# A change to a kernel

A Trainium2 kernel in Tile for eight cores. Each change is traced through the code before it is run; then its result is given, and at the end why.

## The inputs

From the reference program:

~~~python
D_MODEL = 1024
BATCH = 1
SEQ = 256
DEPTH = 2
HEAD_DIM = 64
H_A = 4
H_B = 4
H_C = 8
D_MIX = (H_A + H_B + H_C) * HEAD_DIM
IDX_HEADS = 8
IDX_DIM = 64
TOPK_MAX = 256
DILATIONS = ((128, 1), (512, 4), (2048, 16))
Q_BLOCK = 128
D_FF = 2816
N_MOD = 9
IN_COLS = 3 * D_MIX + IDX_HEADS * IDX_DIM + IDX_DIM + IDX_HEADS
EPS = 1e-6
kernel_name = 'hybrid_dsa_stickbreak_dilated_macaron_adaln'
_drawn_inputs = setup_float32
def setup_float32(seed: int = 0) -> dict:
    key = jax.random.key(0)
    ks = jax.random.split(key, 24)
    f32 = jnp.float32
    L, D = DEPTH, D_MODEL
    def nrm(k, shape, scale):
        return jax.random.normal(k, shape, f32) * scale
    def gain(k, shape):
        return 1.0 + 0.05 * jax.random.normal(k, shape, f32)
    return {
        'x': nrm(ks[0], (BATCH, SEQ, D), 1.0),
        'c': nrm(ks[1], (BATCH, D), 1.0),
        'w_ada': nrm(ks[2], (L, D, N_MOD * D), 0.5 * D ** -0.5),
        'b_ada': nrm(ks[3], (L, N_MOD * D), 0.02),
        'norm_ffn1': gain(ks[4], (L, D)),
        'w_gate1': nrm(ks[5], (L, D, D_FF), D ** -0.5),
        'w_up1': nrm(ks[6], (L, D, D_FF), D ** -0.5),
        'w_down1': nrm(ks[7], (L, D_FF, D), D_FF ** -0.5),
        'norm_mix': gain(ks[8], (L, D)),
        'w_in': nrm(ks[9], (L, D, IN_COLS), D ** -0.5),
        'qn_a': gain(ks[10], (L, HEAD_DIM)),
        'kn_a': gain(ks[11], (L, HEAD_DIM)),
        'qn_c': gain(ks[12], (L, HEAD_DIM)),
        'kn_c': gain(ks[13], (L, HEAD_DIM)),
        'g_out': gain(ks[14], (L, D_MIX)),
        'w_out': nrm(ks[15], (L, D_MIX, D), D_MIX ** -0.5),
        'norm_ffn2': gain(ks[16], (L, D)),
        'w_gate2': nrm(ks[17], (L, D, D_FF), D ** -0.5),
        'w_up2': nrm(ks[18], (L, D, D_FF), D ** -0.5),
        'w_down2': nrm(ks[19], (L, D_FF, D), D_FF ** -0.5),
    }
def setup_float32(seed=0):
    import zlib
    import numpy as np
    out = dict(_drawn_inputs(seed))
    spreads = {}
    factors = {'norm_ffn1': 3.479,
     'qn_a': 6.543,
     'kn_a': 7.548,
     'qn_c': 5.5,
     'kn_c': 6.939,
     'norm_ffn2': 4.286}
    for name, (base, spread) in spreads.items():
        noise = np.random.default_rng([zlib.crc32(name.encode()), seed]).standard_normal(out[name].shape)
        drawn = base * np.exp(spread * noise) if base else spread * noise
        out[name] = jnp.asarray(drawn.astype(out[name].dtype))
    for name, factor in factors.items():
        out[name] = (out[name] * factor).astype(out[name].dtype)
    return out
def setup_inputs():
    return {k: jnp.asarray(v).astype(jnp.bfloat16) for k, v in setup_float32(0).items()}
~~~

## The kernel

This version passes the check below. Parts that the changes do not touch are left out, as marked.

~~~python
import contextlib
import numpy as np
import concourse.bass as bass
from concourse import mybir
BF = mybir.dt.bfloat16
H16 = mybir.dt.float16
F32 = mybir.dt.float32
I32 = mybir.dt.int32
ALU = mybir.AluOpType
ACT = mybir.ActivationFunctionType
AX = mybir.AxisListType
# ... lines 12 to 17 stand in the diff
    return {
        "x": (None, None, CORES),
# ... lines 20 to 32 left out
def _consts():
# ... lines 34 to 53 left out
    bc = np.zeros((8, 128, 384), np.float32)
# ... lines 55 to 77 left out
def _body(tc, ins, out):
    nc = tc.nc
    pid = nc.partition_id()
    hf = pid % 2
    hd = pid // 2
    cn = {k: nc.inline_tensor(v, name="c_" + k) for k, v in _consts().items()}
    with contextlib.ExitStack() as es:
        pool = es.enter_context(tc.sbuf_pool(name="sb", bufs=1))
        rot = es.enter_context(tc.sbuf_pool(name="rot", bufs=1))
        ps = es.enter_context(tc.psum_pool(name="ps", bufs=1))
        def mm_tile(shape, dt=F32, name="mm"):
            return ps.tile(shape, dt, name=name, tag="mm", bufs=6)
        def sm_tile(shape, dt=F32, name="sm"):
            return ps.tile(shape, dt, name=name, tag="sm", bufs=2)
        def tmp(shape, dt, name, bufs=1):
# ... lines 93 to 184 stand in the diff
        blk = load_const("blk", [128, 2], cn["blk"][:, :], F32)
        hmask = load_const("hmask", [128, 2], cn["hmask"][bass.ds(pid, 1)].rearrange("o p f -> (o p) f"), F32)
        idxmask = load_const("idxmask", [128, 256], cn["idxmask"][bass.ds(hf, 1)].rearrange("o p f -> (o p) f"), F32)
# ... lines 188 to 194 stand in the diff
        nc.vector.memset(phalf[:], -0.5)
        gsc = pool.tile([128, 3], F32, name="gsc")
        nc.vector.memset(gsc[:], 0.5)
# ... lines 198 to 218 stand in the diff
                inc = cc.remote_dma_broadcast_einops(dst, src, remote_sem=recv, **kw)
                cc.wait_inc(recv, inc, acquire=[dst])
        def gather(dst, src, stream):
# ... lines 222 to 224 left out
        md = {l: pool.tile([128, 9], F32, name=f"md{l}") for l in range(2)}
        gain = {l: pool.tile([128, 3], F32, name=f"gain{l}") for l in range(2)}
        gates = {l: pool.tile([128, 3], F32, name=f"gate{l}") for l in range(2)}
        def mods_send(l, ms, name):
            nm = len(ms)
            p = sm_tile([128, nm, 8], name="pm" + name)
            for i, m in enumerate(ms):
                for b in range(8):
                    mm(p[:, i, b:b + 1], lhsT=ada[l][:, m * 1024 + b * 128:m * 1024 + b * 128 + 128], rhs=cond[:], start=True, stop=True)
            ms_ = pool.tile([128, 8, nm], F32, name="ms" + name)
            nc.scalar.copy(ms_[:], p[:].rearrange("p m b -> p b m"))
            mr = pool.tile([128, 8, nm], F32, name="mr" + name)
            a2a(mr[:], ms_[:], "M")
            return mr
        def mods_recv(l, mr, nm, name, spans):
            red = pool.tile([128, nm], F32, name="red" + name)
            nc.vector.tensor_reduce(out=red[:], in_=mr[:].rearrange("p r m -> p m r"), axis=AX.X, op=ALU.add)
            o = 0
            for a, b in spans:
                nc.vector.tensor_add(md[l][:, a:b], red[:, o:o + b - a], colt[:, l * 9 + a:l * 9 + b])
                o += b - a
# ... lines 246 to 254 stand in the diff
            nc.tensor.transpose(xp[:, h * 128:(h + 1) * 128], x0[:, h, :], identb[:])
        for h in range(2):
            nc.vector.tensor_copy(xT[h][:], xp[:, h * 128:(h + 1) * 128])
        PW = 132
        def x_first(l, s, h):
            pay = tmp([128, PW], H16, "pay", 4)
            sq = tmp([128, 128], F32, "sq", 2)
            nc.scalar.activation(sq[:], xT[h][:], ACT.Square)
            nc.vector.tensor_scalar(out=pay[:, 0:128], in0=xT[h][:], scalar1=gain[l][:, s:s + 1], scalar2=None, op0=ALU.mult)
            if s == 0:
                nc.vector.tensor_copy(pay[:, 128:130], md[l][:, 0:4:3])
            else:
                nc.vector.tensor_copy(pay[:, 128:130], md[l][:, 3 * s:3 * s + 1].to_broadcast([128, 2]))
            return pay, sq
        def x_send(ctx, h, rcv):
            pay, sq = ctx
            st = sm_tile([128, 1], name="st")
            mm(st[:], lhsT=sq[:], rhs=cst[:], start=True, stop=True)
            nc.vector.tensor_scalar(out=pay[:, 130:132].bitcast(F32), in0=st[:], scalar1=EPS / 8, scalar2=None, op0=ALU.add)
            gather(rcv[:, h].bitcast(I32), pay[:].bitcast(I32), "AB"[h])
        def new_rcv(l, s):
# ... lines 276 to 282 stand in the diff
            rb = [None, None]
            def r_first(h):
                ms = tmp([128, 1], F32, "msf", 2)
                nc.vector.tensor_reduce(out=ms[:], in_=rcv[:, h, :, 130:132].bitcast(F32).rearrange("p k c -> p c k"), axis=AX.X, op=ALU.add)
# ... lines 287 to 292 stand in the diff
                first = None
                for q, w in enumerate((wg, wu)):
                    for j in range(8):
                        x = mm(p[0:n, q, :], lhsT=w[:, j, o:o + n], rhs=rcv[:, h, j, 0:129], start=(j == 0), stop=(j == 7))
                        first = first or x
                if rc is not None:
                    rp = sm_tile([128, 128], name="rp")
                    mm(rp[:], lhsT=rc[:].to_broadcast([128, 128]), rhs=identf[:], start=True, stop=True)
                    rb[h] = tmp([128, 128], F32, "rbf", 2)
                    nc.scalar.copy(rb[h][:], rp[:])
# ... lines 303 to 315 stand in the diff
                    for r in range(8):
                        mm(p[r // 4][:, r % 4, :], lhsT=d[0:n, b, r * 128:(r + 1) * 128], rhs=hid[h][0:n, b, :],
# ... lines 318 to 324 left out
            def finish(h, rs):
# ... lines 326 to 336 left out
                nl, ns, nr = nxt
                box = []
                def a():
# ... lines 340 to 343 left out
                    box.append(x_first(nl, ns, h))
                def b():
# ... lines 346 to 364 stand in the diff
                post()
            fA[0]()
            fB = finish(1, down(1))
            fA[1]()
            return fB
        brow = {}
        def bias_row(l, rcv, part):
            ti, th = win[l]
            if part == 0:
                brow[l] = pool.tile([1, 1160], H16, name=f"brow{l}", tag="brow")
            w, o, n, d0 = ((ti, 0, 512, 0), (ti, 512, 136, 512), (th, 0, 512, 648))[part]
            p = mm_tile([1, 512], name="pb")
# ... lines 377 to 383 stand in the diff
            rbq = tmp([128, 256], F32, "rbq")
            rrow_q = rrow[:, bass.ds(hf * 128, 128)]
            hs = (slice(0, 128), slice(128, 256))
            bias_row(l, rcv, 0)
            br = brow[l]
            def own(j):
                return rm[:, bass.ds(hf, 1), j, 0:128].rearrange("p o t -> p (o t)")
            def stats(h):
                ms[h] = tmp([128, 1], F32, "ms", 2)
                nc.vector.tensor_reduce(out=ms[h][:], in_=rm[:, h, :, 130:132].bitcast(F32).rearrange("p k c -> p c k"), axis=AX.X, op=ALU.add)
                rc[h] = tmp([128, 1], F32, "rc", 2)
# ... lines 395 to 399 left out
            def spread(h):
                rp = sm_tile([128, 256], name="rp2")
                mm(rp[0:1, 128:256], lhsT=rinv[h][:], rhs=identf[:], start=True, stop=False, skip_group_check=True)
                mm(rp[:, 0:128], lhsT=rc[h][:].to_broadcast([128, 128]), rhs=identf[:], start=True, stop=True, skip_group_check=True)
                nc.scalar.copy(rrow[:, hs[h]], rp[0:1, 128:256])
                nc.scalar.copy(rbq[:, hs[h]], rp[:, 0:128])
# ... lines 406 to 413 stand in the diff
            def proj_v(h):
                for j in range(8):
                    mm(pv[:, h, :], lhsT=rm[:, h, j, 0:128], rhs=th[:, j, 256:448], start=(h == 0 and j == 0), stop=False, skip_group_check=True)
            def rank1(dst, lhsT, rhs):
                mm(dst, lhsT=lhsT, rhs=rhs, start=False, stop=True, skip_group_check=True)
            KK = tmp([128, 256], H16, "KK")
            ki2 = tmp([128, 256], H16, "ki2")
            Q1 = tmp([128, 256], H16, "Q1")
            K1 = tmp([128, 256], H16, "K1")
            V = tmp([128, 2, 192], H16, "V")
            def evac_kk(h):
                nc.vector.tensor_mul(KK[:, hs[h]], pkk[:, hs[h]], rbq[:, hs[h]])
# ... lines 426 to 434 stand in the diff
                nv = tmp([128, 4], F32, "nv", 2)
                nc.vector.tensor_scalar(out=nv[:], in0=pn[:], scalar1=1.0 / 64, scalar2=e2[h][:], op0=ALU.mult, op1=ALU.add)
                nr = tmp([128, 4], F32, "nr", 2)
                nc.gpsimd.tensor_tensor(out=nr[:], in0=nv[:], in1=phalf[:, 0:4], op=ALU.pow)
                return nr
            def norm2(h, nr):
                nk2 = tmp([128, 4, 64], F32, "nk2", 2)
                nc.scalar.copy(nk2[:], nr[:].unsqueeze(2).to_broadcast([128, 4, 64]))
                pnb = sm_tile([128, 2, 128], name="pnb")
                for q in range(2):
                    mm(pnb[:, q, :], lhsT=nk2[:, 2 * q:2 * q + 2, :].rearrange("p a b -> p (a b)"), rhs=identf[:], start=True, stop=True)
                nb = tmp([128, 2, 128], F32, "nb", 2)
# ... lines 447 to 460 stand in the diff
            pv = mm_tile([128, 2, 192], name="pv")
            proj_v(0)
            rank1(pkk[:, hs[0]], br[:, 512:640], rrow[:, hs[0]])
            for q in range(2):
# ... lines 465 to 507 stand in the diff
                for g in range(2):
                    for q in range(2):
                        ksrc = (ki2 if q == 0 else KK)[64 * q:64 * q + 64, :]
# ... lines 511 to 521 stand in the diff
                    m8 = tmp([128, 8], F32, "m8", 2)
                    nc.vector.max(out=m8[:], in_=wk[:])
                    yield m8
# ... lines 525 to 530 left out
            def step(n):
                r = None
# ... lines 533 to 582 stand in the diff
            pc = tmp([128, 384], H16, "pc")
            dg = tmp([128, 3, 128], H16, "dg")
            QB = ((0, 128), (128, 256))
# ... lines 586 to 605 stand in the diff
            nc.vector.tensor_tensor_reduce(out=la2[:], in0=pa[:], in1=mb[:], scale=-1.0, scalar=3.0e38, op0=ALU.add, op1=ALU.min, accum_out=mx[:, 2:3])
            pct = mm_tile([128, 3, 128], name="pct")
# ... lines 608 to 619 stand in the diff
            nc.scalar.activation(pac[:], la2[:], ACT.Exp, bias=mx[:, 2:3], scale=-1.0, accum_out=lsum[:, 2:3])
            nc.vector.reciprocal(rls[:, 2:3], lsum[:, 2:3])
            nc.vector.tensor_scalar(out=dg[:, 2, :], in0=ident16[:], scalar1=rls[:, 2:3], scalar2=None, op0=ALU.mult)
# ... lines 623 to 628 left out
            for b in range(2):
                mm(pocq[:, 1, :], lhsT=ptc[:, 1 + b, :], rhs=V[:, b, 128:192], start=(b == 0), stop=(b == 1))
# ... lines 631 to 638 stand in the diff
            for h in range(2):
                nc.scalar.activation(sqo[:], pocq[:, h, :], ACT.Square, scale=512.0 ** -0.5, accum_out=sto[:, h:h + 1])
# ... lines 641 to 661 left out
            ro = tmp([128, 6], F32, "ro")
            warm(4)
            pyc = mm_tile([128, 2, 128], name="pyc")
            pyb = mm_tile([128, 2, 128], name="pyb")
            for h in range(2):
                for k in range(8):
                    mm(pyc[:, h, :], lhsT=oc[0:64, k, hs[h]], rhs=wo[l][0:64, k, :], start=(k == 0), stop=(k == 7))
                    if k % 2 == 0:
                        mm(pyb[:, h, :], lhsT=oc[64:128, k + h, 0:128], rhs=wo[l][64:128, 4 + k // 2, :], start=(k == 0), stop=(k == 6))
            nc.vector.tensor_reduce(out=so[:, 0:4], in_=oc[:, :, 256:264].bitcast(F32).rearrange("p k c -> p c k"), axis=AX.X, op=ALU.add)
# ... lines 672 to 687 stand in the diff
                for g in range(2):
                    mm(pyt[h][:], lhsT=y3[h][:, g, :], rhs=ident16[:], start=(g == 0), stop=False)
# ... lines 690 to 699 stand in the diff
        rcv = new_rcv(0, 0)
        ctx = [x_first(0, 0, h) for h in range(2)]
        for h in range(2):
            x_send(ctx[h], h, rcv)
        warm(5)
        fin = pool.tile([128, 2, 8, 128], BF, name="fin")
# ... lines 706 to 756 stand in the diff
~~~

## The check

Each version is built for the chip and then run in the instruction-level simulator with its race detector on. The run must end, and the outputs must be finite and agree with the reference within bounds. A version can fail by a data race, a semaphore race, a deadlock, NaN or inf, wrong values, a read of memory that it has not written, or a refusal by the build. The simulator fills memory that was never written with NaN and refuses most reads of bytes that still belong to an earlier tile. Tile gives a tile its slot at its first write; tiles of one tag take their slots in the order in which the code first writes them, while other ready work may be reordered; a deadlock over slots is found when the kernel is built.

## Change 1, to the kernel above

~~~diff
--- before.py
+++ after.py
@@ -12,6 +12,7 @@
 GROUPS = [list(range(8))]
 CORES = ("core_a", "core_b", "hbm")
 NEG = -1.0e30
+DEPTH = 4
 EPS = 1e-6
 MB = [(0, 128), (128, 128), (256, 96)]
 def input_shard_spec():
@@ -93,92 +94,99 @@
             return rot.tile(shape, dt, name=name, tag=name, bufs=bufs)
         def mm(*a, **k):
             return nc.tensor.matmul(*a, **k)
-        paced = []
         SYNC = mybir.DependencyInfo(mybir.DependencyClass.Sync, mybir.DependencyReason.DATA)
-        def gate(after):
-            paced.append(after)
-        def dma(dst, src, depth=2):
+        chain = []
+        todo = []
+        def start(dst, src, after=None):
             i = nc.sync.dma_start(out=dst, in_=src)
-            if depth and len(paced) >= depth:
-                tc.add_manual_dep(i.ins, paced[-depth].ins.name, SYNC, reason="pace")
-            if depth:
-                paced.append(i)
-            return i
+            if after is not None:
+                tc.add_manual_dep(i.ins, after.ins.name, SYNC, reason="gate")
+            if len(chain) >= DEPTH:
+                tc.add_manual_dep(i.ins, chain[-DEPTH].ins.name, SYNC, reason="pace")
+            chain.append(i)
+        def dma(dst, src):
+            todo.append((dst, src))
+        def issue(n=None, after=None):
+            n = len(todo) if n is None else n
+            for dst, src in todo[:n]:
+                start(dst, src, after)
+            del todo[:n]
         rows = pool.tile([64, 128], BF, name="rows")
         nc.vector.memset(rows[:], 0.0)
         ada = {0: pool.tile([128, 9216], BF, name="ada0", tag="ada"), 1: None}
-        def load_ada(l, m0, m1, depth=2):
-            dma(ada[l][:, m0 * 1024:m1 * 1024], ins["w_ada"][l][:, m0 * 1024:m1 * 1024], depth)
+        def load_ada(l, m0, m1):
+            dma(ada[l][:, m0 * 1024:m1 * 1024], ins["w_ada"][l][:, m0 * 1024:m1 * 1024])
         def load_const(name, shape, src, dt):
             t = pool.tile(shape, dt, name=name)
             dma(t[:], src)
             return t
-        nc.scalar.dma_start(out=rows[24:25, :], in_=ins["c"][:, :])
-        load_ada(0, 0, 2, 3)
+        crow = pool.tile([1, 128], BF, name="crow")
+        nc.scalar.dma_start(out=crow[:], in_=ins["c"][:, :])
+        load_ada(0, 0, 1)
+        load_ada(0, 1, 2)
+        load_ada(0, 3, 4)
+        x0 = pool.tile([128, 2, 128], BF, name="x0")
+        dma(x0[:], ins["x"][0].rearrange("(h p) f -> p h f", p=128))
+        issue()
+        scr = pool.tile([128, 1], F32, name="scr")
+        scr2 = pool.tile([128, 1], F32, name="scr2")
+        nc.vector.memset(scr[:], 0.0)
+        one = pool.tile([1, 1], BF, name="one")
+        nc.vector.memset(one[:], 1.0)
+        def table(fn):
+            nc.scalar.activation(scr2[:], scr[:], fn)
+        table(ACT.Silu)
         identf = pool.tile([128, 128], F32, name="identf")
         nc.scalar.dma_start(out=identf[:], in_=cn["identf"][:, :])
-        load_ada(0, 3, 4, 3)
         for i, n in enumerate(("norm_ffn1", "norm_mix", "norm_ffn2")):
             nc.scalar.dma_start(out=rows[18 + 2 * i:20 + 2 * i, :], in_=ins[n][:, :])
-        x0 = pool.tile([128, 2, 128], BF, name="x0")
-        dma(x0[:], ins["x"][0].rearrange("(h p) f -> p h f", p=128), 3)
         bada = ins["b_ada"].rearrange("l (m c) -> (l m) c", c=1024)
-        dma(rows[0:18, :], bada[:, bass.ds(pid * 128, 128)], 0)
+        nc.scalar.dma_start(out=rows[0:18, :], in_=bada[:, bass.ds(pid * 128, 128)])
         ident16 = pool.tile([128, 128], H16, name="ident16")
         identb = pool.tile([128, 128], BF, name="identb")
         nc.vector.tensor_copy(identb[:], identf[:])
         nc.vector.tensor_copy(ident16[:], identf[:])
-        def load_gu(l, i, depth=2):
+        def load_gu(l, i):
             r = []
             for n, nm in (("wg", "w_gate"), ("wu", "w_up")):
                 t = pool.tile([128, 8, 352], BF, name=f"{n}{l}{i}", tag=n, bufs=3)
                 s = ins[f"{nm}{i}"][l].rearrange("(j p) f -> p j f", p=128)
                 for a in range(2):
-                    dma(t[:, 4 * a:4 * a + 4], s[:, 4 * a:4 * a + 4], depth)
+                    dma(t[:, 4 * a:4 * a + 4], s[:, 4 * a:4 * a + 4])
                 r.append(t)
             return r
-        def load_down(l, i, depth=2):
+        def load_down(l, i):
             d = pool.tile([128, 3, 1024], BF, name=f"wd{l}{i}", tag="wd", bufs=3)
             for b in range(2):
-                dma(d[:, b, :], ins[f"w_down{i}"][l][b * 128:b * 128 + 128, :], depth)
-            dma(d[0:96, 2, :], ins[f"w_down{i}"][l][256:352, :], depth)
+                dma(d[:, b, :], ins[f"w_down{i}"][l][b * 128:b * 128 + 128, :])
+            dma(d[0:96, 2, :], ins[f"w_down{i}"][l][256:352, :])
             return d
         def alloc_in(l):
             return (pool.tile([128, 8, 648], BF, name=f"wi{l}"), pool.tile([128, 8, 512], BF, name=f"wh{l}"))
-        def load_in(l, part, depth=2):
+        def load_in(l, part):
             w = ins["w_in"][l]
             ti, th = win[l]
             if part == 0:
                 s = w[:, 768:1352].rearrange("(j p) f -> p j f", p=128)
                 for a in range(4):
-                    dma(ti[:, 2 * a:2 * a + 2, 0:512], s[:, 2 * a:2 * a + 2, 0:512], depth)
-                dma(ti[:, :, 576:648], s[:, :, 512:584], depth)
-                dma(ti[:, :, 512:576], w[:, bass.ds(hd * 64 + 1608, 64)].rearrange("(j p) f -> p j f", p=128), depth)
+                    dma(ti[:, 2 * a:2 * a + 2, 0:512], s[:, 2 * a:2 * a + 2, 0:512])
+                dma(ti[:, :, 576:648], s[:, :, 512:584])
+                dma(ti[:, :, 512:576], w[:, bass.ds(hd * 64 + 1608, 64)].rearrange("(j p) f -> p j f", p=128))
             else:
                 for dst, off, idx in ((0, 0, hd), (64, 2120, pid), (128, 256, hd), (192, 2632, pid),
                                       (256, 512, hd), (320, 1864, hd), (384, 3144, pid), (448, 1352, hd)):
-                    dma(th[:, :, dst:dst + 64], w[:, bass.ds(idx * 64 + off, 64)].rearrange("(j p) f -> p j f", p=128), depth)
-        def load_out(l, depth=2):
+                    dma(th[:, :, dst:dst + 64], w[:, bass.ds(idx * 64 + off, 64)].rearrange("(j p) f -> p j f", p=128))
+        def load_out(l):
             t = pool.tile([128, 12, 128], BF, name=f"wo{l}")
-            dma(t[0:64, 0:8], ins["w_out"][l][512:1024, :].rearrange("(k p) f -> p k f", p=64), depth)
-            dma(t[64:128, 0:8], ins["w_out"][l][0:512, :].rearrange("(k p) f -> p k f", p=64), depth)
-            dma(t[0:64, 8:12], ins["w_out"][l][0:256, :].rearrange("(k p) f -> p k f", p=64), depth)
+            dma(t[0:64, 0:8], ins["w_out"][l][512:1024, :].rearrange("(k p) f -> p k f", p=64))
+            dma(t[64:128, 0:8], ins["w_out"][l][0:512, :].rearrange("(k p) f -> p k f", p=64))
+            dma(t[0:64, 8:12], ins["w_out"][l][0:256, :].rearrange("(k p) f -> p k f", p=64))
             return t
         gu, wd, win, wo = {}, {}, {}, {}
         gu[0, 1] = load_gu(0, 1)
         wd[0, 1] = load_down(0, 1)
         load_ada(0, 2, 3)
-        load_ada(0, 4, 6)
-        load_ada(0, 6, 8)
-        load_ada(0, 8, 9)
-        for l in range(2):
-            for dst, off, idx in ((0, 512, pid), (64, 256, hd)):
-                dma(rows[32 + l:33 + l, dst:dst + 64], ins["g_out"][l:l + 1, bass.ds(idx * 64 + off, 64)], 0)
-            for dst in (0, 64):
-                dma(rows[34 + l:35 + l, dst:dst + 64], ins["g_out"][l:l + 1, bass.ds(hd * 64, 64)], 0)
-        for i, n in enumerate(("qn_a", "qn_c", "kn_a", "kn_c")):
-            c0 = 64 * (i % 2)
-            dma(rows[36 + 2 * (i // 2):38 + 2 * (i // 2), c0:c0 + 64], ins[n][:, :], 0)
+        load_ada(0, 4, 5)
         win[0] = alloc_in(0)
         load_in(0, 0)
         load_in(0, 1)
@@ -188,7 +196,7 @@
         biasc = load_const("biasc", [128, 2, 384], cn["biasc"][bass.ds(pid, 1)].rearrange("o p s f -> (o p) s f"), H16)
         biasa = load_const("biasa", [128, 2, 256], cn["biasa"][bass.ds(pid, 1)].rearrange("o p s f -> (o p) s f"), H16)
         maskb = load_const("maskb", [128, 256], cn["maskb"][bass.ds(hf, 1)].rearrange("o p f -> (o p) f"), H16)
-        wo[0] = load_out(0)
+        issue()
         cst = pool.tile([128, 1], F32, name="cst")
         nc.vector.memset(cst[:], 1.0 / 1024)
         phalf = pool.tile([128, 8], F32, name="phalf")
@@ -198,21 +206,14 @@
         nc.vector.memset(gsc[:, 1:2], 1.0)
         wz = pool.tile([128, 512], H16, name="wz")
         nc.vector.memset(wz[:], 0.0)
-        scr = pool.tile([128, 1], F32, name="scr")
-        scr2 = pool.tile([128, 1], F32, name="scr2")
-        nc.vector.memset(scr[:], 0.0)
-        def table(fn):
-            nc.scalar.activation(scr2[:], scr[:], fn)
         def warm(n):
             t = mm_tile([128, 512], name="warm")
             for i in range(n):
                 mm(t[:], lhsT=ident16[:], rhs=wz[:], start=True, stop=True)
-        rt = sm_tile([128, 32], BF, name="rt")
-        nc.tensor.transpose(rt[:], rows[0:32, :], identb[0:32, 0:32])
-        colt = pool.tile([128, 32], F32, name="colt")
-        nc.vector.tensor_copy(colt[:], rt[:])
+        pc_ = sm_tile([128, 1], name="pcond")
+        mm(pc_[:], lhsT=crow[:], rhs=one[:], start=True, stop=True)
         cond = pool.tile([128, 1], H16, name="cond")
-        nc.scalar.activation(cond[:], colt[:, 24:25], ACT.Silu)
+        nc.scalar.activation(cond[:], pc_[:], ACT.Silu)
         def exchange(dst, src, stream, **kw):
             with tc.collective(replica_groups=GROUPS, shared_outs=[dst], sems=1, stream=stream) as cc:
                 (recv,) = cc.sems
@@ -246,9 +247,13 @@
         def gain_cols(l, s0, s1):
             nc.vector.scalar_tensor_tensor(out=gain[l][:, s0:s1], in0=md[l][:, 3 * s0 + 1:3 * s1 - 1:3], scalar=1.0,
                                            in1=colt[:, 18 + 2 * s0 + l:17 + 2 * s1 + l:2], op0=ALU.add, op1=ALU.mult)
-        def gate_cols(l):
-            nc.vector.tensor_mul(gates[l][:], md[l][:, 2:9:3], gsc[:])
+        def gate_cols(l, s0, s1):
+            nc.vector.tensor_mul(gates[l][:, s0:s1], md[l][:, 3 * s0 + 2:3 * s1:3], gsc[:, s0:s1])
         mra = mods_send(0, [0, 1, 3], "a")
+        rt = sm_tile([128, 32], BF, name="rt")
+        nc.tensor.transpose(rt[:], rows[0:32, :], identb[0:32, 0:32])
+        colt = pool.tile([128, 32], F32, name="colt")
+        nc.vector.tensor_copy(colt[:], rt[:])
         xT = [pool.tile([128, 128], F32, name=f"xT{h}") for h in range(2)]
         xp = sm_tile([128, 256], BF, name="xp")
         for h in range(2):
@@ -276,7 +281,7 @@
             return pool.tile([128, 2, 8, PW], H16, name=f"rcv{l}{s}", tag=f"rcv{s}")
         def residual(p, l, s, h):
             nc.vector.scalar_tensor_tensor(out=xT[h][:], in0=p, scalar=gates[l][:, s:s + 1], in1=xT[h][:], op0=ALU.mult, op1=ALU.add)
-        def ffn(l, i, s, rcv, nxt, prev, hook=None):
+        def ffn(l, i, s, rcv, nxt, prev, loads=(0, 0), hook=None):
             wg, wu = gu[l, i]
             d = wd[l, i]
             hid = [tmp([128, 3, 128], H16, "hid", 2) for _ in range(2)]
@@ -287,6 +292,7 @@
                 rc = tmp([128, 1], F32, "rcf", 2)
                 nc.gpsimd.tensor_tensor(out=rc[:], in0=ms[:], in1=phalf[:, 0:1], op=ALU.pow)
                 return rc
+            pend = []
             def block(h, b, rc=None):
                 o, n = MB[b]
                 p = mm_tile([128, 2, 129], name="pgu")
@@ -303,13 +309,21 @@
                 bc = tmp([128, 2], F32, "bcol", 3)
                 nc.vector.tensor_copy(bc[0:n, :], p[0:n, :, 128])
                 t1 = tmp([128, 2, 128], F32, "t1", 3)
-                nc.vector.tensor_mul(t1[0:n], p[0:n, :, 0:128], rb[h][0:n, :].unsqueeze(1).to_broadcast([n, 2, 128]))
+                nc.vector.tensor_mul(t1[0:n, 0, :], p[0:n, 0, 0:128], rb[h][0:n, :])
                 sg = tmp([128, 128], F32, "sg", 3)
                 nc.scalar.activation(sg[0:n, :], t1[0:n, 0, :], ACT.Silu, bias=bc[0:n, 0:1])
-                nc.vector.scalar_tensor_tensor(out=hid[h][0:n, b, :], in0=t1[0:n, 1, :], scalar=bc[0:n, 1:2],
-                                               in1=sg[0:n, :], op0=ALU.add, op1=ALU.mult)
+                nc.vector.tensor_mul(t1[0:n, 1, :], p[0:n, 1, 0:128], rb[h][0:n, :])
+                flush()
+                def fin_():
+                    nc.vector.scalar_tensor_tensor(out=hid[h][0:n, b, :], in0=t1[0:n, 1, :], scalar=bc[0:n, 1:2],
+                                                   in1=sg[0:n, :], op0=ALU.add, op1=ALU.mult)
+                pend.append(fin_)
                 return first
+            def flush():
+                if pend:
+                    pend.pop()()
             def down(h):
+                flush()
                 snd = tmp([128, 8, 128], H16, "snd", 2)
                 p = [mm_tile([128, 4, 128], name="pd") for _ in range(2)]
                 for b, (o, n) in enumerate(MB):
@@ -346,19 +360,18 @@
                     x_send(box[0], h, nr)
                 return a, b
             rc = r_first(0)
-            first = block(0, 0, rc)
+            issue(loads[0], block(0, 0, rc))
             block(0, 1)
             prev[0]()
             block(0, 2)
             prev[1]()
-            gate(first)
             if nxt is None:
                 dgate = tmp([128, 128], H16, "dgate")
                 nc.vector.tensor_scalar(out=dgate[:], in0=ident16[:], scalar1=gates[l][:, s:s + 1], scalar2=None, op0=ALU.mult)
             fA = finish(0, down(0))
+            rc = r_first(1)
+            issue(loads[1], block(1, 0, rc))
             post = hook() if hook else None
-            rc = r_first(1)
-            block(1, 0, rc)
             block(1, 1)
             block(1, 2)
             if post:
@@ -377,7 +390,7 @@
             for j in range(8):
                 mm(p[:, 0:n], lhsT=rcv[:, 0, j, 129:130], rhs=w[:, j, o:o + n], start=(j == 0), stop=(j == 7))
             nc.scalar.copy(brow[l][:, d0:d0 + n], p[:, 0:n])
-        def mix(l, rcv, rm, nxt, prev):
+        def mix(l, rcv, rm, nxt, prev, loads, hook):
             ti, th = win[l]
             ms, rc, rinv, e2, rb = ([None, None] for _ in range(5))
             rrow = tmp([1, 256], H16, "rrow")
@@ -406,8 +419,8 @@
             def proj_kk(h):
                 for j in range(8):
                     mm(pkk[:, hs[h]], lhsT=ti[:, j, 512:640], rhs=rm[:, h, j, 0:128], start=(h == 0 and j == 0), stop=False, skip_group_check=True)
-            def proj_qk(h):
-                for q in range(2):
+            def proj_qk(h, qs=(0, 1)):
+                for q in qs:
                     for j in range(8):
                         mm(pqk[:, q, hs[h]], lhsT=th[:, j, q * 128:q * 128 + 128], rhs=rm[:, h, j, 0:128],
                            start=(h == 0 and q == 0 and j == 0), stop=False, skip_group_check=True)
@@ -426,9 +439,11 @@
                 nc.vector.tensor_mul(ki2[0:64, hs[h]], pkk[64:128, hs[h]], rbq[64:128, hs[h]])
             def evac_v(h):
                 nc.scalar.mul(V[:, h, :], pv[:, h, :], rc[h][:])
-            def norm1(h):
+            def norm0(h):
                 sqk = tmp([128, 2, 128], F32, "sqk", 2)
                 nc.scalar.activation(sqk[:], pqk[:, :, hs[h]], ACT.Square)
+                return sqk
+            def norm1(h, sqk):
                 pn = sm_tile([128, 4], name="pn")
                 for q in range(2):
                     mm(pn[:, 2 * q:2 * q + 2], lhsT=sqk[:, q, :], rhs=blk[:], start=True, stop=True)
@@ -447,14 +462,15 @@
                 nc.scalar.mul(nb[:, 0, :], pnb[:, 0, :], gam[:, l:l + 1])
                 nc.scalar.copy(nb[:, 1, :], pnb[:, 1, :])
                 return nb
+            table(ACT.Exp)
+            bias_row(l, rcv, 0)
+            bias_row(l, rcv, 2)
             prev[0]()
             bias_row(l, rcv, 1)
             pkk = mm_tile([128, 256], name="pkk")
             proj_kk(0)
             stats(0)
             prev[1]()
-            bias_row(l, rcv, 2)
-            table(ACT.Exp)
             pqk = mm_tile([128, 2, 256], name="pqk")
             proj_qk(0)
             spread(0)
@@ -465,43 +481,43 @@
                 rank1(pqk[:, q, hs[0]], br[:, 648 + q * 128:776 + q * 128], rrow[:, hs[0]])
             rank1(pv[:, 0, :], rrow[:, hs[0]], br[:, 904:1096])
             evac_kk(0)
-            nrA = norm1(0)
             evac_v(0)
-            nbA = norm2(0, nrA)
-            nc.vector.tensor_mul(Q1[:, hs[0]], pqk[:, 0, hs[0]], nbA[:, 0, :])
-            nc.vector.tensor_mul(K1[:, hs[0]], pqk[:, 1, hs[0]], nbA[:, 1, :])
+            sqA = norm0(0)
             for j in range(8):
                 x = mm(pkk[:, hs[1]], lhsT=ti[:, j, 512:640], rhs=rm[:, 1, j, 0:128], start=False, stop=False, skip_group_check=True)
                 if j == 0:
-                    gate(x)
+                    issue(loads, x)
             stats(1)
             pqi = mm_tile([128, 4, 128], name="pqi")
             def proj_qi(b):
                 for j in range(8):
                     mm(pqi[:, b, :], lhsT=ti[:, j, b * 128:b * 128 + 128], rhs=own(j), start=(b == 0 and j == 0), stop=False, skip_group_check=True)
+            nrA = norm1(0, sqA)
             proj_qi(0)
-            proj_qi(1)
             spread(1)
             pwi = sm_tile([128, 8], name="pwi")
             for j in range(8):
                 mm(pwi[:], lhsT=own(j), rhs=ti[:, j, 640:648], start=(j == 0), stop=False)
-            proj_qi(2)
+            proj_qi(1)
             mm(pwi[:], lhsT=rrow_q, rhs=br[:, 640:648], start=False, stop=True)
             rank1(pkk[:, hs[1]], br[:, 512:640], rrow[:, hs[1]])
             rank1(pqi[:, 0, :], br[:, 0:128], rrow_q)
             rank1(pqi[:, 1, :], br[:, 128:256], rrow_q)
+            proj_qi(2)
             proj_qi(3)
             rank1(pqi[:, 2, :], br[:, 256:384], rrow_q)
             rank1(pqi[:, 3, :], br[:, 384:512], rrow_q)
-            evac_kk(1)
             wsel = tmp([128, 8], F32, "wsel")
             nc.vector.tensor_copy(wsel[:], pwi[:])
+            wdg = tmp([128, 8, 128], H16, "wdg")
+            for h in (5, 7):
+                nc.gpsimd.tensor_scalar(out=wdg[:, h, :], in0=ident16[:], scalar1=wsel[:, h:h + 1], scalar2=None, op0=ALU.mult)
+            evac_kk(1)
             qi = tmp([128, 4, 128], H16, "qi")
             nc.scalar.copy(qi[:, 0:2], pqi[:, 0:2])
+            for h in (0, 2, 1, 3, 4, 6):
+                nc.vector.tensor_scalar(out=wdg[:, h, :], in0=ident16[:], scalar1=wsel[:, h:h + 1], scalar2=None, op0=ALU.mult)
             nc.scalar.copy(qi[:, 2:4], pqi[:, 2:4])
-            wdg = tmp([128, 8, 128], H16, "wdg")
-            for h in range(8):
-                nc.vector.tensor_scalar(out=wdg[:, h, :], in0=ident16[:], scalar1=wsel[:, h:h + 1], scalar2=None, op0=ALU.mult)
             rl = tmp([128, 8, 256], H16, "rl")
             for gp in range(2):
                 pr = [mm_tile([128, 2, 256], name="pr") for _ in range(2)]
@@ -511,11 +527,20 @@
                         mm(pr[q][:, g, :], lhsT=qi[64 * q:64 * q + 64, 2 * gp + g, :], rhs=ksrc, start=True, stop=True)
                 nc.vector.tensor_scalar(out=rl[:, 4 * gp:4 * gp + 3:2, :], in0=pr[0][:], scalar1=0.0, scalar2=None, op0=ALU.max)
                 nc.scalar.activation(rl[:, 4 * gp + 1:4 * gp + 4:2, :], pr[1][:], ACT.Relu)
+            pqb = sm_tile([128, 128], name="pqb")
+            for j in range(8):
+                mm(pqb[0:64, :], lhsT=th[:, j, 448:512], rhs=own(j), start=(j == 0), stop=False)
+            mm(pqb[0:64, :], lhsT=br[:, 1096:1160], rhs=rrow_q, start=False, stop=True)
+            proj_qk(1, (0,))
             psc = mm_tile([128, 256], name="psc")
             for i, h in enumerate((0, 2, 1, 3, 4, 6, 5, 7)):
                 mm(psc[:], lhsT=wdg[:, h, :], rhs=rl[:, h, :], start=(i == 0), stop=(i == 7))
             S = tmp([128, 256], F32, "S")
             nc.vector.tensor_add(S[:], psc[:], idxmask[:])
+            qbr = tmp([128, 128], F32, "qbr")
+            nc.scalar.copy(qbr[0:64, :], pqb[0:64, :])
+            qb = tmp([128, 128], H16, "qb")
+            nc.gpsimd.tensor_tensor(out=qb[0:64, :], in0=qbr[0:64, :], in1=rbq[0:64, bass.ds(hf * 128, 128)], op=ALU.mult)
             def topk():
                 wk = S
                 for it in range(8):
@@ -533,50 +558,66 @@
                 for _ in range(n):
                     r = next(tk)
                 return r
-            proj_qk(1)
+            proj_qk(1, (1,))
             for q in range(2):
                 rank1(pqk[:, q, hs[1]], br[:, 648 + q * 128:776 + q * 128], rrow[:, hs[1]])
+            sqB = norm0(1)
+            pz = mm_tile([128, 256], name="pz")
+            mm(pz[:], lhsT=ident16[:], rhs=maskb[:], start=True, stop=False)
+            mm(pz[:], lhsT=qb[0:64, :], rhs=KK[0:64, ::-1], start=False, stop=True)
+            tz = tmp([128, 256], F32, "tz")
+            nc.scalar.activation(tz[:], pz[:], ACT.Tanh, scale=1.0 / 16)
+            uu = tmp([128, 256], F32, "uu")
+            nc.gpsimd.tensor_scalar(out=uu[:], in0=tz[:], scalar1=-0.5, scalar2=0.5, op0=ALU.mult, op1=ALU.add)
             step(3)
-            nrB = norm1(1)
+            nrB = norm1(1, sqB)
+            proj_v(1)
+            rank1(pv[:, 1, :], rrow[:, hs[1]], br[:, 904:1096])
+            nbA = norm2(0, nrA)
             raw = tmp([128, 2, 128], F32, "raw")
             nc.scalar.copy(raw[:], pqk[:, :, hs[1]])
-            pqb = sm_tile([128, 128], name="pqb")
-            for j in range(8):
-                mm(pqb[0:64, :], lhsT=th[:, j, 448:512], rhs=own(j), start=(j == 0), stop=False)
-            mm(pqb[0:64, :], lhsT=br[:, 1096:1160], rhs=rrow_q, start=False, stop=True)
-            qbr = tmp([128, 128], F32, "qbr")
-            nc.scalar.copy(qbr[0:64, :], pqb[0:64, :])
-            qb = tmp([128, 128], H16, "qb")
-            nc.gpsimd.tensor_tensor(out=qb[0:64, :], in0=qbr[0:64, :], in1=rbq[0:64, bass.ds(hf * 128, 128)], op=ALU.mult)
-            proj_v(1)
-            rank1(pv[:, 1, :], rrow[:, hs[1]], br[:, 904:1096])
+            step(1)
+            pp = tmp([128, 257], F32, "pp")
+            nc.gpsimd.memset(pp[:, 0:1], 1.0)
+            nc.vector.tensor_tensor_scan(out=pp[:, 1:257], data0=uu[:], data1=uu[:], initial=1.0, op0=ALU.mult, op1=ALU.bypass)
+            ab = tmp([128, 256], H16, "ab")
+            nc.gpsimd.tensor_tensor(out=ab[:, ::-1], in0=pp[:, 0:256], in1=pp[:, 1:257], op=ALU.subtract)
+            step(1)
+            nc.vector.tensor_mul(Q1[:, hs[0]], pqk[:, 0, hs[0]], nbA[:, 0, :])
+            step(1)
+            nc.vector.tensor_mul(K1[:, hs[0]], pqk[:, 1, hs[0]], nbA[:, 1, :])
             evac_v(1)
-            pz = mm_tile([128, 256], name="pz")
-            mm(pz[:], lhsT=ident16[:], rhs=maskb[:], start=True, stop=False)
             pl = mm_tile([128, 384], name="pl")
             for i in range(2):
                 mm(pl[:], lhsT=ident16[:], rhs=biasc[:, i, :], start=(i == 0), stop=False, skip_group_check=True)
             pa = mm_tile([128, 256], name="pa")
             for i in range(2):
                 mm(pa[:], lhsT=ident16[:], rhs=biasa[:, i, :], start=(i == 0), stop=False, skip_group_check=True)
-            mm(pz[:], lhsT=qb[0:64, :], rhs=KK[0:64, ::-1], start=False, stop=True)
-            tz = tmp([128, 256], F32, "tz")
-            nc.scalar.activation(tz[:], pz[:], ACT.Tanh, scale=1.0 / 16)
             nbB = norm2(1, nrB)
-            uu = tmp([128, 256], F32, "uu")
-            nc.gpsimd.tensor_scalar(out=uu[:], in0=tz[:], scalar1=-0.5, scalar2=0.5, op0=ALU.mult, op1=ALU.add)
             nc.gpsimd.tensor_tensor(out=K1[:, hs[1]], in0=raw[:, 1, :], in1=nbB[:, 1, :], op=ALU.mult)
             nc.gpsimd.tensor_tensor(out=Q1[:, hs[1]], in0=raw[:, 0, :], in1=nbB[:, 0, :], op=ALU.mult)
-            step(6)
-            pp = tmp([128, 257], F32, "pp")
-            nc.gpsimd.memset(pp[:, 0:1], 1.0)
-            nc.vector.tensor_tensor_scan(out=pp[:, 1:257], data0=uu[:], data1=uu[:], initial=1.0, op0=ALU.mult, op1=ALU.bypass)
-            ab = tmp([128, 256], H16, "ab")
-            nc.gpsimd.tensor_tensor(out=ab[:, ::-1], in0=pp[:, 0:256], in1=pp[:, 1:257], op=ALU.subtract)
+            pay = tmp([128, 264], H16, "payo")
+            nc.gpsimd.memset(pay[64:128, 128:256], 0.0)
+            sqo = tmp([128, 64], F32, "sqo", 2)
+            sto = tmp([128, 4], F32, "sto")
+            pbt = mm_tile([128, 2, 128], H16, name="pbt")
+            for b in range(2):
+                nc.tensor.transpose(pbt[:, b, :], ab[:, b * 128:(b + 1) * 128], ident16[:])
+            ptb = tmp([128, 2, 128], H16, "ptb")
+            nc.scalar.copy(ptb[:], pbt[:])
+            pob = mm_tile([128, 192], name="pob")
+            for b in range(2):
+                mm(pob[64:128, 0:128], lhsT=V[:, b, 64:128], rhs=ptb[:, b, :], start=(b == 0), stop=(b == 1))
+            pobq = sm_tile([128, 64], name="pobq")
+            for b in range(2):
+                mm(pobq[:], lhsT=ptb[:, b, :], rhs=V[:, b, 64:128], start=(b == 0), stop=(b == 1))
+            nc.scalar.mul(pay[64:128, 0:128], pob[64:128, 0:128], gcol[64:128, l:l + 1])
+            nc.scalar.activation(sqo[:], pobq[:], ACT.Square, scale=1.0 / 16, accum_out=sto[:, 2:3])
             mm(pl[:, 0:128], lhsT=Q1[64:128, 0:128], rhs=K1[64:128, 0:128], start=False, stop=True, skip_group_check=True)
             mm(pl[:, 128:384], lhsT=Q1[64:128, 128:256], rhs=K1[64:128, :], start=False, stop=True, skip_group_check=True)
             mm(pa[:], lhsT=Q1[0:64, bass.ds(hf * 128, 128)], rhs=K1[0:64, :], start=False, stop=True, skip_group_check=True)
-            step(3)
+            step(4)
+            post = hook() if hook else None
             mx = tmp([128, 3], F32, "mx")
             lsum = tmp([128, 3], F32, "lsum")
             rls = tmp([128, 3], F32, "rls")
@@ -586,20 +627,11 @@
             for q, (o, n) in enumerate(QB):
                 nc.vector.tensor_reduce(out=mx[:, q:q + 1], in_=pl[:, o:o + n], axis=AX.X, op=ALU.max, negate=True)
                 nc.scalar.activation(pc[:, o:o + n], pl[:, o:o + n], ACT.Exp, bias=mx[:, q:q + 1], accum_out=lsum[:, q:q + 1])
-            pay = tmp([128, 264], H16, "payo")
-            nc.gpsimd.memset(pay[64:128, 128:256], 0.0)
-            sqo = tmp([128, 64], F32, "sqo", 2)
-            sto = tmp([128, 4], F32, "sto")
-            pbt = mm_tile([128, 2, 128], H16, name="pbt")
-            for b in range(2):
-                nc.tensor.transpose(pbt[:, b, :], ab[:, b * 128:(b + 1) * 128], ident16[:])
-            ptb = tmp([128, 2, 128], H16, "ptb")
-            nc.scalar.copy(ptb[:], pbt[:])
-            step(2)
+            step(3)
             nc.vector.reciprocal(rls[:, 0:2], lsum[:, 0:2])
             for q in range(2):
                 nc.vector.tensor_scalar(out=dg[:, q, :], in0=ident16[:], scalar1=rls[:, q:q + 1], scalar2=None, op0=ALU.mult)
-            m8 = step(1)
+            m8 = step(2)
             mb = tmp([128, 256], F32, "mb")
             nc.vector.tensor_scalar(out=mb[:], in0=S[:], scalar1=m8[:, 7:8], scalar2=NEG, op0=ALU.is_lt, op1=ALU.mult)
             la2 = tmp([128, 256], F32, "la2")
@@ -608,12 +640,6 @@
             mm(pct[:, 0, :], lhsT=pc[:, 0:128], rhs=dg[:, 0, :], start=True, stop=True)
             for b in range(2):
                 mm(pct[:, 1 + b, :], lhsT=pc[:, 128 + b * 128:256 + b * 128], rhs=dg[:, 1, :], start=True, stop=True)
-            pob = mm_tile([128, 192], name="pob")
-            for b in range(2):
-                mm(pob[64:128, 0:128], lhsT=V[:, b, 64:128], rhs=ptb[:, b, :], start=(b == 0), stop=(b == 1))
-            pobq = sm_tile([128, 64], name="pobq")
-            for b in range(2):
-                mm(pobq[:], lhsT=ptb[:, b, :], rhs=V[:, b, 64:128], start=(b == 0), stop=(b == 1))
             ptc = tmp([128, 3, 128], H16, "ptc")
             nc.scalar.copy(ptc[:], pct[:])
             pac = tmp([128, 256], H16, "pac")
@@ -631,8 +657,6 @@
             pat = mm_tile([128, 2, 128], name="pat")
             for b in range(2):
                 mm(pat[:, b, :], lhsT=pac[:, b * 128:(b + 1) * 128], rhs=dg[:, 2, :], start=True, stop=True)
-            nc.scalar.mul(pay[64:128, 0:128], pob[64:128, 0:128], gcol[64:128, l:l + 1])
-            nc.scalar.activation(sqo[:], pobq[:], ACT.Square, scale=1.0 / 16, accum_out=sto[:, 2:3])
             pta = tmp([128, 2, 128], H16, "pta")
             nc.vector.tensor_copy(pta[:], pat[:])
             nc.scalar.mul(pay[0:64, 0:256], poc[:], gcol[0:64, l:l + 1])
@@ -672,16 +696,19 @@
             nc.gpsimd.tensor_tensor(out=ro[:, 0:4], in0=so[:, 0:4], in1=phalf[:, 0:4], op=ALU.pow)
             y3 = [tmp([128, 3, 128], H16, "y3", 2) for _ in range(2)]
             pyt = [mm_tile([128, 128], name="pyt") for _ in range(2)]
-            pya = [[mm_tile([128, 2, 128], name="pya") for _ in range(2)]][0]
+            pya = [mm_tile([128, 2, 128], name="pya") for _ in range(2)]
+            for h in range(2):
+                nc.scalar.mul(y3[h][:, 0, :], pyc[:, h, :], ro[:, h:h + 1])
+                nc.vector.tensor_scalar(out=y3[h][:, 1, :], in0=pyb[:, h, :], scalar1=ro[:, 2 + h:3 + h], scalar2=None, op0=ALU.mult)
+            if post:
+                post()
+            warm(2)
             for kk in range(4):
                 for t in range(2):
                     w = wo[l][0:64, 8 + kk, :] if t == 0 else wo[l][64:128, kk, :]
                     for h in range(2):
                         mm(pya[t][64 * t:64 * t + 64, h, :], lhsT=od[64 * t:64 * t + 64, 2 * kk + h, 0:64], rhs=w,
                            start=(kk == 0 and h == 0), stop=(kk == 3), skip_group_check=True)
-            for h in range(2):
-                nc.scalar.mul(y3[h][:, 0, :], pyc[:, h, :], ro[:, h:h + 1])
-                nc.vector.tensor_scalar(out=y3[h][:, 1, :], in0=pyb[:, h, :], scalar1=ro[:, 2 + h:3 + h], scalar2=None, op0=ALU.mult)
             nc.vector.tensor_reduce(out=so[:, 4:6], in_=od[:, :, 64:68].bitcast(F32).rearrange("p k c -> p c k"), axis=AX.X, op=ALU.add)
             nc.gpsimd.tensor_tensor(out=ro[:, 4:6], in0=so[:, 4:6], in1=phalf[:, 0:2], op=ALU.pow)
             for h in range(2):
@@ -690,10 +717,13 @@
             for h in range(2):
                 nc.vector.tensor_scalar(out=y3[h][0:64, 2, :], in0=pya[0][0:64, h, :], scalar1=ro[0:64, 4 + h:5 + h], scalar2=None, op0=ALU.mult)
                 nc.scalar.mul(y3[h][64:128, 2, :], pya[1][64:128, h, :], ro[64:128, 4 + h:5 + h])
+            ctx = []
+            for h in range(2):
                 mm(pyt[h][:], lhsT=y3[h][:, 2, :], rhs=ident16[:], start=False, stop=True)
                 residual(pyt[h][:], l, 1, h)
-                nl, ns, nr_ = nxt
-                x_send(x_first(nl, ns, h), h, nr_)
+                ctx.append(x_first(nxt[0], nxt[1], h))
+            for h in range(2):
+                x_send(ctx[h], h, nxt[2])
             warm(3)
         mods_recv(0, mra, 3, "a", ((0, 2), (3, 4)))
         gain_cols(0, 0, 1)
@@ -706,51 +736,67 @@
         nop = (lambda: None, lambda: None)
         gcol = pool.tile([128, 4], F32, name="gcol")
         gam = pool.tile([128, 2], F32, name="gam")
+        for dst, off, idx in ((0, 512, pid), (64, 256, hd)):
+            nc.scalar.dma_start(out=rows[32:34, dst:dst + 64], in_=ins["g_out"][:, bass.ds(idx * 64 + off, 64)])
+        for dst in (0, 64):
+            nc.scalar.dma_start(out=rows[34:36, dst:dst + 64], in_=ins["g_out"][:, bass.ds(hd * 64, 64)])
+        for i, n in enumerate(("qn_a", "qn_c", "kn_a", "kn_c")):
+            c0 = 64 * (i % 2)
+            nc.scalar.dma_start(out=rows[36 + 2 * (i // 2):38 + 2 * (i // 2), c0:c0 + 64], in_=ins[n][:, :])
         def hook0():
-            mrb = mods_send(0, [2, 4, 5, 6, 7, 8], "b")
+            mrb = mods_send(0, [2, 4], "b")
             rt2 = sm_tile([128, 32], BF, name="rt2")
             nc.tensor.transpose(rt2[:], rows[32:64, :], identb[32:64, 32:64])
             def post():
-                mods_recv(0, mrb, 6, "b", ((2, 3), (4, 9)))
-                gain_cols(0, 1, 3)
-                gate_cols(0)
                 nc.vector.tensor_copy(gcol[:], rt2[:, 0:4])
                 colt2 = tmp([128, 4], F32, "colt2")
                 nc.vector.tensor_copy(colt2[:], rt2[:, 4:8])
                 nc.vector.scalar_tensor_tensor(out=gam[:], in0=colt2[:, 0:2], scalar=0.125, in1=colt2[:, 2:4], op0=ALU.mult, op1=ALU.mult)
+                mods_recv(0, mrb, 2, "b", ((2, 3), (4, 5)))
+                gain_cols(0, 1, 2)
+                gate_cols(0, 0, 1)
+            return post
+        def hook0b():
+            mrd = mods_send(0, [5, 6, 7, 8], "d")
+            def post():
+                mods_recv(0, mrd, 4, "d", ((5, 9),))
+                gain_cols(0, 2, 3)
+                gate_cols(0, 1, 3)
             return post
         def hook1():
             mrc = mods_send(1, list(range(9)), "c")
             def post():
                 mods_recv(1, mrc, 9, "c", ((0, 9),))
                 gain_cols(1, 0, 3)
-                gate_cols(1)
+                gate_cols(1, 0, 3)
             return post
         end = nop
         for l in range(2):
             rm = new_rcv(l, 1)
-            end = ffn(l, 1, 0, rcv, (l, 1, rm), end, hook0 if l == 0 else None)
-            if l == 1:
-                load_in(1, 1)
-                wo[1] = load_out(1)
-            rcv2 = new_rcv(l, 2)
-            mix(l, rcv, rm, (l, 2, rcv2), end)
+            end = ffn(l, 1, 0, rcv, (l, 1, rm), end, (0, 0) if l == 0 else (5, 8), hook0 if l == 0 else None)
             if l == 0:
-                gu[0, 2] = load_gu(0, 2, 3)
-                wd[0, 2] = load_down(0, 2, 3)
+                load_ada(0, 5, 7)
+                load_ada(0, 7, 9)
+                wo[0] = load_out(0)
+                gu[0, 2] = load_gu(0, 2)
+                wd[0, 2] = load_down(0, 2)
                 ada[1] = pool.tile([128, 9216], BF, name="ada1", tag="ada")
                 for m in range(0, 9, 2):
-                    load_ada(1, m, min(m + 2, 9), 3)
+                    load_ada(1, m, min(m + 2, 9))
             else:
-                gu[1, 2] = load_gu(1, 2, 3)
-                wd[1, 2] = load_down(1, 2, 3)
+                gu[1, 2] = load_gu(1, 2)
+                wd[1, 2] = load_down(1, 2)
+            rcv2 = new_rcv(l, 2)
+            mix(l, rcv, rm, (l, 2, rcv2), end, None, hook0b if l == 0 else None)
             if l == 0:
                 rcv = new_rcv(1, 0)
-                end = ffn(0, 2, 2, rcv2, (1, 0, rcv), nop, hook1)
                 gu[1, 1] = load_gu(1, 1)
                 wd[1, 1] = load_down(1, 1)
                 win[1] = alloc_in(1)
                 load_in(1, 0)
+                load_in(1, 1)
+                wo[1] = load_out(1)
+                end = ffn(0, 2, 2, rcv2, (1, 0, rcv), nop, (4, 4), hook1)
             else:
                 end = ffn(1, 2, 2, rcv2, None, nop)
                 end[0]()
~~~

### Trace

1. Hunks in order.
- `DEPTH = 4`: module constant.
- DMA helpers: `gate`/`paced` become `chain`, `todo`, `start`, `issue`. Loads are queued and started later. `crow` and `one` are added, `scr` moves up, and some of the `rows` DMAs change queue.
- `wo[0]`, later ada columns and the `g_out`/`qn` rows leave the prologue.
- `cond` now comes from a `crow` matmul into an sm bank. `colt` is built after `mods_send(0, [0, 1, 3], "a")`, and `gate_cols` takes a range.
- ffn: `loads`, `pend`/`flush`, split `t1` products, hook after `block(1, 0, rc)`.
- mix: signature; `proj_qk(h, qs)`; `norm0`/`norm1`; an added `bias_row(l, rcv, 0)` and an earlier `bias_row(l, rcv, 2)`; reordering of qi, wdg, pqb, pz, pob, pbt; a hook.
- Tail: `y3` earlier, both residuals before the sends.
- Driver: `hook0b`, `rows` DMAs on ACT, load lists moved before use.

2. Is every queued load started before its reader is written?
- Prologue: `issue()` runs after x0 and again after maskb, so gu[0,1], wd[0,1], ada columns 2 and 4, win[0] and the constants are started.
- ffn(0,1) has loads (0, 0), and `todo[:0]` starts nothing.
- mix(0): `issue(loads, x)` with None starts all of ada 5..8, wo[0], gu[0,2], wd[0,2] and ada1. `hook0b` and the `wo[l]` matmuls come after it.
- Before ffn(0,2), `todo` holds 4 + 3 + 6 + 8 + 3 = 24 entries. It starts 4 + 4: gu[1,1], wd[1,1] and one piece of win[1].
- ffn(1,1) starts 5 + 8, which completes load_in(1,0) and load_in(1,1).
- mix(1) starts wo[1], gu[1,2] and wd[1,2]. The counts agree with every reader.

3. Can the ada1 loads block `hook0b`, which reads ada0? Tag `ada` has one slot. The ada1 loads are written in mix(0) before `mods_send(0, [5, 6, 7, 8], "d")`, so they wait for ada0's release. The ada0 loads come earlier in `todo`, so the hook's matmuls need nothing from ada1. With DEPTH 4, the pace edge of an ada1 load points backwards only. There is no cycle.

4. Are the rows and cond legal? `memset(rows[:], 0.0)` covers row 24, which is no longer loaded. `crow` [1,128] as lhsT and `one` [1,1] as rhs give [128,1]. Both are bf16, and K is 1. `one` is memset before use. `rows[32:40]` is loaded before hook0's `rt2` transpose. `rows[0:24]` is loaded before `rt`.

5. Does the ffn reorder keep `hid`? `pend` holds at most one closure. Each block flushes the previous one, and `down` flushes the last. For blocks 0, 1, 2 the closures run in blocks 1 and 2 and in `down(h)`, so `hid` is complete before the down matmuls. `bc`, `t1` and `sg` have 3 buffers and only two blocks overlap.

6. Now the `brow` tile in mix. The diff's hunks jump from old line 383 to old line 406, both at offset +13, so lines 384 to 405 stay. Among them stand `bias_row(l, rcv, 0)` and `br = brow[l]`. The later hunk adds `bias_row(l, rcv, 0)` again, with `bias_row(l, rcv, 2)` after it. Is the second call harmless?
- Inside: `if part == 0: brow[l] = pool.tile([1, 1160], H16, name=f"brow{l}", tag="brow")`. Each part-0 call makes a new tile.
- First call: tile A is made and `nc.scalar.copy(brow[l][:, d0:d0 + n], ...)` writes A[0:512]. Then `br` is A.
- Second call: `brow[l]` becomes tile B and B[0:512] is written. Part 2 writes B[648:1160]; part 1 writes B[512:648].
- `br` is not rebound in any printed line. It still names A.

7. Which parts of A are read? Besides A[0:512]: `rank1(pkk[:, hs[0]], br[:, 512:640], ...)`, then `br[:, 648:776]`, `br[:, 776:904]`, `br[:, 904:1096]`, `br[:, 640:648]` and `br[:, 1096:1160]`. Only A[0:512] was written, so columns 512 to 1159 have no writer under that name. At l = 0, A is the first tile in the `brow` slot, so those bytes were never written by anyone. The first such read is the rank1 into pkk, a matmul operand that is NaN by the simulator's fill. If such reads were let through, their results would enter KK, Q1, K1 and V.

8. Does the slot of B deadlock first? Tag `brow` in `pool` has one buffer, so B's first write waits for A's release, after the last read of `br`. That last read is the `rank1(pv[:, 1, :], ...)` after norm1(1).
- The three `pb` banks of the repeated part 0, part 2 and part 1 stay full until then. With pkk, pqk and pv, all six mm slots are taken.
- pqi waits for pkk. pkk is freed by evac_kk(1), which needs `br` (A) and spread(1) in the sm tag, and nothing from B.
- pqi takes the freed slot and is freed by the qi copies. pr[0] can finish both of its g matmuls and be emptied by the max, then pr[1], and so on for gp 1. psc is freed by S and pz by tz.
- The last `br` read needs pv only. A is then released and B written.
- So a schedule exists if blocked work is passed over, as other ready work may be. A scheduler that will not pass the blocked ACT copies would report a slot deadlock instead.

9. Remaining mix reorderings. The pqk bank has one start, at h = 0, q = 0. Per the Trainium skill's PSUM page, a start clears the whole bank's bits on the 32-partition quadrants that the matmul writes (here all four), and later columns written without it overwrite where the bit is clear. `proj_qk(1, (0,))` and `proj_qk(1, (1,))` therefore write fresh columns, and the delayed read of hs[0] finds intact data. pob reads V[:, 1], written by evac_v(1) before it. uu, pp and ab are written before their readers. The new GPSIMD operands `ident16` and `wsel` are in SBUF.

10. In the tail, ctx holds two payloads against 4 `pay` buffers and two `sq` buffers, so both fit. `post` is called before `pya` is written and touches md, gain and gates only.

11. Weighing. The duplicated part-0 call splits the row between two tiles, and every schedule reads columns of `br` that nobody wrote. That is certain in the first mix. A slot deadlock over `brow` and the `pb` banks is possible but did not close into a cycle. NaN downstream is the same fault seen later. The forecast is a read of memory never written.

Verdict before the run: it reads memory that it has not written, or goes out of bounds (chance of passing: 4 in 100).

### Result

The version deadlocked.

~~~text
concourse.bass_interp.DeadlockException: Deadlock detected!
Tile pp_2218 (needed by I-2219, InstMemset from kernel.py::581) is waiting for a slot of tag 'pp' (without tag= or offset=, a tile's tag is its name) of pool 'rot' (bufs=1); all of that tag's slots are held by pp_936.
Tile payo_2246 (needed by I-2247, InstMemset from kernel.py::600) is waiting for a slot of tag 'payo' (without tag= or offset=, a tile's tag is its name) of pool 'rot' (bufs=1); all of that tag's slots are held by payo_964.
Tile brow0_614 (needed by I-624, InstTensorCopy from kernel.py::392) is waiting for a slot of tag 'brow' of pool 'sb' (bufs=1); all of that tag's slots are held by brow0_597.
If the tiles on a line above must be live at the same time, raise bufs= for their tag or give some of them another tag.
Core 0, ins I-634, InstTensorCopy from kernel.py::392 deadlocked waiting for instruction I-624, InstTensorCopy from kernel.py::392 to start in instruction I-634
Core 0, ins I-647, InstActivation from kernel.py::267 deadlocked waiting for instruction I-634, InstTensorCopy from kernel.py::392 to start in instruction I-647
Core 0, ins I-659, InstTensorCopy from kernel.py::392 deadlocked waiting for instruction I-647, InstActivation from kernel.py::267 to start in instruction I-659
Core 0, ins I-678, InstMatmult from kernel.py::96 deadlocked waiting for instruction I-647, InstActivation from kernel.py::267 to complete in instruction I-678
Core 0, ins I-679, InstTensorScalarPtr from kernel.py::278 deadlocked waiting for instruction I-678, InstMatmult from kernel.py::96 to complete in instruction I-679
Core 0, ins I-682, InstRemoteDMABroadcastHostgenTriggerAnt from kernel.py::220 deadlocked waiting for instruction I-679, InstTensorScalarPtr from kernel.py::278 to complete in instruction I-682
Core 0, ins I-683, InstRemoteWaitInc from kernel.py::221 deadlocked waiting for instruction I-682, InstRemoteDMABroadcastHostgenTriggerAnt from kernel.py::220 to complete in instruction I-683
[cut]
~~~

## Trying a fix

Step 6 found the repeated `bias_row(l, rcv, 0)`: its tile is brow0_614, kept out by brow0_597, which `br` names. Copy I-624 blocks copy I-634 and Square I-647, hence send I-682, whose data `br`'s readers need. The added call must go; the kept one sets `br`.

~~~diff
--- before.py
+++ after.py
@@ -464,5 +464,4 @@
                 return nb
             table(ACT.Exp)
-            bias_row(l, rcv, 0)
             bias_row(l, rcv, 2)
             prev[0]()
~~~

One `brow` tile per layer now takes all three parts, and `br` names it, so no copy waits for a second slot and every column read is written; the `pp` and `payo` waits were consequences. The topk steps still total 15, and the load counts 4 + 4, 5 + 8 and the rest cover all 24 entries. The remaining risk is a fault the deadlock hid in the reordered mix or in left-out lines. Chance of passing: 85 in 100.

The patched version passed the check.

The pass confirms that the repeated call set off the deadlock, and that the patched version has no fault that this check reports; nothing was run on a chip. It does not show that the deadlock hid nothing, since the patch also takes away the reads of unwritten `br` columns that step 7 found. The patch cures the fault for the check and gives up no other line of the change. "The added call must go" is too strong: dropping the kept call and binding `br` after the added one would also leave one tile.

## Why change 1 failed

The rule comes from the check's stated terms and the message: a tile gets a slot at its first write, and a one-slot tag frees only after the earlier tile's last access, here `rank1(pv[:, 1, :], rrow[:, hs[1]], br[:, 904:1096])`. The kernel runs its body under `tc.manual_schedule` with the scalar engine among the listed ones, so that engine's instructions are issued in the order written, which gives the "to start" edges. Before the change a single part-0 call kept one tile.

On a chip. The build stops while the instructions are being ordered, so no program exists and nothing reaches a chip.

The trace in hindsight. Step 6 found the second tile and step 8 asked the right question, but let its answer hang on a condition that the build did not meet: "So a schedule exists if blocked work is passed over". Its next sentence names the outcome that came, a scheduler that will not pass the blocked ACT copies, but leaves it open; for the rest the step looked only at PSUM slots. "The last `br` read needs pv only" is false, since that read also needs `rrow[:, hs[1]]`. The step also says that evac_kk(1) "needs `br` (A) and spread(1) in the sm tag, and nothing from B", which holds for data but not for order on the scalar engine.

The printed order is `bias_row(l, rcv, 0)`, `bias_row(l, rcv, 2)`, `prev[0]()`. So the first two copies into the second tile stand on the scalar engine before the Square that prepares the half-1 send, and `spread(1)` depends on that send through `stats(1)`. No step followed `rrow[:, hs[1]]` back through `prev`.

Step 11 repeats that the deadlock "did not close into a cycle", which is false, and it ranked wrongly: a slot deadlock is found at the build, before any simulated read. The unwritten columns 512 to 1159 of the first tile, in step 7, are a real second fault by the code, but no run reached it. The patched version lacks it, since `br` and `brow[l]` are one tile. In step 10, "touches md, gain and gates only" is false too, since `mods_recv` also writes a `red` tile; nothing turned on it.

To carry over. When a change makes a second tile of a one-slot tag while the first still has readers, as a duplicated call does here, trace the old tile's last reader back through every producer, including sends from a callback, and check whether any of them waits for the new tile's first write, by data or by standing behind it in the order of one engine.
